# A change to a kernel

A Trainium2 kernel in raw Bass. Each change is traced through the code before it is run; then its result is given, and at the end why.

## The inputs

From the reference program:

~~~python
D_MODEL = 1024
BATCH = 1
SEQ = 256
DEPTH = 2
N_MIXERS = 2
N_RWKV_LAYERS = (DEPTH + 1) // 2
N_DSA_LAYERS = DEPTH // 2
N_META = 16
D_FF = 2816
NORM_EPS = 1e-6
HEAD_DIM = 64
ROPE_DIM = HEAD_DIM // 4
ROPE_THETA = 500000.0
RWKV_HEADS = D_MODEL // HEAD_DIM
D_DECAY_LORA = 64
D_AAA_LORA = 64
D_GATE_LORA = 160
RWKV_LN_EPS = 64e-5
ATT_HEADS = D_MODEL // HEAD_DIM
ATT_KV_HEADS = 4
ATT_GROUP = ATT_HEADS // ATT_KV_HEADS
IDX_HEADS = 8
IDX_DIM = 64
TOPK_MAX = 256
Q_BLOCK = 128
ATT_Q_W = ATT_HEADS * HEAD_DIM
ATT_KV_W = ATT_KV_HEADS * HEAD_DIM
IDX_Q_W = IDX_HEADS * IDX_DIM
ATT_SPLITS = (ATT_Q_W, ATT_Q_W + ATT_KV_W, ATT_Q_W + 2 * ATT_KV_W,
              ATT_Q_W + 2 * ATT_KV_W + IDX_Q_W, ATT_Q_W + 2 * ATT_KV_W + IDX_Q_W + IDX_DIM)
ATT_IN_W = ATT_Q_W + 2 * ATT_KV_W + IDX_Q_W + IDX_DIM + IDX_HEADS
DEPTH_2 = 1
HEAD_DIM_A = 64
N_HEADS_A = 8
WIDTH_A = N_HEADS_A * HEAD_DIM_A
DILATED_BRANCHES = ((128, 1), (512, 4), (2048, 16))
N_HEADS_B = 8
def setup_inputs(seed=0):
    out = dict(first_inputs(seed))
    for name, value in second_inputs(seed + 1).items():
        if name != "x":
            out[name + "_2"] = value
    return out
def setup_inputs(seed=0):
    import zlib
    import numpy as np
    out = dict(_drawn_inputs(seed))
    spreads = {}
    factors = {'rk_w1': 3.436,
     'rk_w2': 3.603,
     'rk_k_k': 3.227,
     'rk_lnx_g': 2.735,
     'at_q_g': 8.0,
     'at_k_g': 8.0,
     'norm_mix_g_2': 3.861,
     'qnorm_a_g_2': 8.0,
     'knorm_a_g_2': 7.873,
     'cq_norm_g_2': 8.0,
     'ckv_norm_g_2': 7.044,
     'qnorm_b_g_2': 8.0,
     'knorm_b_g_2': 8.0,
     'norm_ffn_g_2': 4.856}
    for name, (base, spread) in spreads.items():
        noise = np.random.default_rng([zlib.crc32(name.encode()), seed]).standard_normal(out[name].shape)
        drawn = base * np.exp(spread * noise) if base else spread * noise
        out[name] = __import__('jax').numpy.asarray(drawn.astype(out[name].dtype))
    for name, factor in factors.items():
        out[name] = (out[name] * factor).astype(out[name].dtype)
    return out
~~~

## The kernel

This version passes the check below. Parts that the changes do not touch are left out, as marked.

~~~python
import math
from contextlib import ExitStack, contextmanager
import numpy as np
import concourse.bass as bass
from concourse import mybir
F32 = mybir.dt.float32
F32R = mybir.dt.float32r
I32 = mybir.dt.int32
ALU = mybir.AluOpType
ACT = mybir.ActivationFunctionType
AX = mybir.AxisListType
D = 1024
KC = D // 128
META = 16
SEQ = 256
T = META + SEQ
# ... lines 17 to 25 left out
CH = 32
NCH = 9
NB = 3
TP = NB * BLK
# ... lines 30 to 46 left out
U0, G0, UN, GN, UW = {}, {}, {}, {}, {}
_u = _g = 0
for _name, _n, _m, _w in STAGES:
    U0[_name], G0[_name], UN[_name], GN[_name], UW[_name] = _u, _g, _n, _m, _w
# ... lines 51 to 58 left out
VEC = {}
# ... lines 60 to 64 left out
    VEC[_name] = _c
    _c += _n
NVEC = _c
# ... lines 68 to 138 left out
class Link:
    def __init__(self, eng, sem):
        self.eng, self.sem, self.n, self.i, self.per = eng, sem, 0, None, 0
    def value(self):
        return self.n if self.i is None else self.i * self.per + self.n
    def do(self, ins):
        ins.then_inc(self.sem, 1)
        self.n += 1
    def sync(self):
        self.eng.wait_ge(self.sem, self.value())
    def __call__(self, ins):
        self.do(ins)
        self.sync()
    @contextmanager
    def loop(self, times, per):
        first = self.n
        with self.eng.Fori(0, times) as i:
            self.i, self.per = i, per
            yield i
            assert self.n - first == per, f"steps {self.n - first}, not {per}"
        self.i = None
        self.n = first + per * times
# ... lines 161 to 175 left out
X0, XM0 = {}, {}
_x = _m = 0
for _name, _n in SPLITS:
    X0[_name], XM0[_name] = _x, _m
# ... lines 180 to 187 left out
def build(nc, t):
    ctx = ExitStack()
    with ctx:
# ... lines 191 to 200 left out
        def sem(name):
            return ctx.enter_context(nc.semaphore(name))
# ... lines 203 to 208 left out
        ident = keep("ident", [128, 128])
        ones = keep("ones", [128, 128])
        bo64 = keep("bo64", [128, 128])
        sel = keep("sel", [128, 88])
        vec = keep("vec", [128, NVEC])
        ss = keep("ss", [128, T])
        rstd = keep("rstd", [128, T])
# ... lines 216 to 218 left out
        xh, xl = [None, None], [None, None]
        xh[0] = xr("xh0", [128, KC, T], F32R)
        xl[0] = xr("xl0", [128, KC, T], F32R)
        after_x0 = xr.here
        xh[1] = xr("xh1", [128, KC, T], F32R)
        xl[1] = xr("xl1", [128, KC, T], F32R)
# ... lines 225 to 232 left out
        sq = ff("sq", [128, 2, 2, T])
        xg = ff("xg", [128, 2, 2, T])
# ... lines 235 to 255 left out
        R_ = rk("R_", [128, KC, TP])
# ... lines 257 to 276 left out
        L_ = QQ = [sc(f"L{e}", [96, TP]) for e in range(4)]
        LT = [sc(f"LT{e}", [96, TP]) for e in range(4)]
        xx_at = sc.here
        XX = [sc(f"XX{e}", [96, TP]) for e in range(4)]
# ... lines 281 to 311 left out
        b2 = Region(after_x1)
        qka = b2("qka", [128, 8, SEQ])
        vat = b2("vat", [128, 2, 512])
        craw = b2("craw", [128, 8, SEQ])
        krope = b2("krope", [128, SEQ])
        cxf_at = b2.here
        qkb = b2("qkb", [96, 16, SEQ])
        vbt = b2("vbt", [128, 2, 512])
        bias = b2("bias", [128, 8, 256])
# ... lines 321 to 326 stand in the diff
        ang = b2("ang", [128, SEQ])
        red = b2("red", [128, SEQ])
        freq = b2("freq", [128, 2])
        distt = b2("distt", [33, 384])
        relb = b2("relb", [33, 8, 128])
        bt = b2("bt", [128, 2, SEQ])
        cvr = b2("cvr", [128, 2, SEQ])
        csq = Region(cxf_at + 4 * 8 * SEQ)("csq", [128, 8, SEQ])
        cxf = Region(cxf_at)("cxf", [128, 8, SEQ])
        attn_at = max(ds_.here, b2.here)
        an = Region(attn_at)
        biasw = Region(attn_at)("biasw", [128, 8, 384])
# ... lines 339 to 350 left out
        PS = ctx.enter_context(nc.psum_tensor("PS", [128, 8, 512], F32))
# ... lines 352 to 358 left out
        s_unit = sem("unit_used")
        s_free = sem("group_drained")
        s_xm = sem("x_made")
        s_xh = sem("x_high")
        s_x = sem("x_low")
        s_sq = sem("squared")
        s_ssa = sem("squares_added")
        s_nmm = sem("norm_summed")
        s_var = sem("mean_square")
        s_std = sem("root")
        s_gate = sem("gate_scaled")
        s_sig = sem("gate_sigmoid")
# ... lines 371 to 379 stand in the diff
        s_bc = sem("last_block_tables_arrived")
        s_tanh, s_ghs = sem("tanh_done"), sem("gate_lora_sigmoid")
        s_lhd, s_lhh, s_lhl = sem("lora_drained"), sem("lora_high"), sem("lora_low")
        s_ghd, s_ghh, s_ghl = sem("gate_lora_drained"), sem("gate_lora_high"), sem("gate_lora_low")
        s_part = sem("part_of_unit")
# ... lines 385 to 393 left out
        s_gm, s_gr = sem("gram_product"), sem("gram_masked")
# ... lines 395 to 411 left out
        s_csq, s_css, s_cnm, s_cv, s_cst = (sem("latent_squared"), sem("latent_squares_added"),
                                            sem("latent_summed"), sem("latent_var"), sem("latent_root"))
        s_ang, s_sin = sem("angles"), sem("sines")
        s_bwm, s_bw, s_bst, s_bld = (sem("bias_rows_product"), sem("bias_rows"), sem("bias_stored"),
# ... lines 416 to 419 left out
        after = {"f0": None, "f1": "f2", "f2": None, "f3": None}
        gain = {"f0": norm_col(0, 0), "f1": norm_col(0, 2), "f2": norm_col(1, 0), "f3": norm_col(1, 2)}
# ... lines 422 to 424 left out
        def bank(G):
            return 2 * (G % 2)
        def mask(k):
            return masks[0:BLK, k, :].unsqueeze(1).broadcast_to([BLK, NB, BLK])
        def blocks(x):
            return x.rearrange("p (b t) -> p b t", b=NB)
        block = ctx.enter_context(nc.Block())
        @block.sync
# ... lines 433 to 441 stand in the diff
                    for u in us:
                        U = u0 + u
                        arrived, split = val(16 * (U // RAW), i, 16), val(2 * (U - RAW + 1), i, 8)
                        s = src[u] if i is None else src[bass.ds(i * 4 + u, 1)].rearrange("o p w -> (o p) w")
                        if i is not None:
                            sp.reg_mov(r_arrived, arrived)
                            sp.reg_mov(r_split, split)
                            arrived, split = r_arrived, r_split
                        if name == "rk_o" and u == 3:
                            sp.wait_ge(s_yc, KC)
                        if U >= RAW:
                            sp.wait_ge(s_raw[U % RAW], arrived)
                            sp.wait_ge(s_lo, split)
                        sp.dma_start(raw[U % RAW][:, 0:w], s).then_inc(s_raw[U % RAW], 16)
                turns(link, UN[name], 4, 0, body, RAW - u0 if u0 < RAW else 0)
            for name, *_ in STAGES:
                load(name)
            sp.wait_ge(s_free, G0["b_ff2"] + 8)
            sp.dma_start(t["out"], outt[:, :, :]).then_inc(s_out, 16)
            sp.wait_ge(s_out, 16)
        @block.gpsimd
# ... lines 463 to 468 stand in the diff
                pool.wait_ge(s_bon, KC)
                for q in range(4):
                    for pp in range(2):
                        if q and pp == 0:
                            pool.wait_ge(s_yvm, 2 * q)
                        for n, (dst, src) in enumerate(((bh[pp], B_), (kh[pp], K_))):
                            ins = tt(dst[:, :].rearrange("p (n t) -> p n t", t=CH),
                                     src[:, 2 * q + pp, :].rearrange("p (n t) -> p n t", t=CH),
# ... lines 477 to 483 stand in the diff
                            pool.wait_ge(s_q, 16 * q + 4 * (lv - 1) + e + 1)
                            tt(blocks(LM[e][:, :]), blocks(LT[e][:, :]), mask(5 + lv), ALU.mult).then_inc(s_lm, 1)
            for name, n, _m, w in STAGES:
                u0 = U0[name]
                def body(us, i):
                    for u in us:
                        U = u0 + u
                        for q, part in enumerate(halves(w)):
                            pool.wait_ge(s_hi, val(2 * U + q + 1, i, 8))
                            if U >= SPL:
                                pool.wait_ge(s_unit, val(2 * (U - SPL) + q + 1, i, 8))
# ... lines 495 to 567 left out
        def _(pe):
            link = Link(pe, None)
            mm = nc.tensor.matmul
# ... lines 571 to 578 left out
            def norm_sum(name, n):
                pe.wait_ge(s_ssa, 8 * (N0[name] + 1))
                mm(PS[:, 6, 0:n], ones[:, :], ss[:, 0:n], start=True, stop=True).then_inc(s_nmm, 1)
            def project(name, n, b, x, norm=None, straight=0):
                def body(us, i):
                    for u in us:
                        U, G = U0[name] + u, G0[name] + u
                        for mi in range(2):
# ... lines 587 to 589 left out
                            for k in range(KC):
                                if x and u == 0 and mi == 0:
                                    pe.wait_ge(s_x, X0[x] + k + 1)
# ... lines 593 to 595 left out
                            last.then_inc(s_unit, 1)
# ... lines 597 to 604 left out
            def project_down(name, n, hh, hl, stride, nk, ready):
                half = nk // 2
                def body(ms, i):
                    for m in ms:
                        G = G0[name] + m
                        for part in range(2):
# ... lines 611 to 613 left out
                            for k in range(half):
# ... lines 615 to 622 left out
                                if k in (7, half - 1):
                                    last.then_inc(s_unit, 1)
# ... lines 625 to 871 left out
            for c in range(KC):
# ... lines 873 to 876 left out
                mm(PS[:, 4 + c % 2, 0:T], bo64[:, :], K_[:, c, 0:T], start=True, stop=True).then_inc(s_mum, 1)
# ... lines 878 to 893 left out
            for g in range(4):
# ... lines 895 to 901 left out
                last.then_inc(*((s_part, 1) if g < 3 else (s_unit, 2)))
# ... lines 903 to 914 left out
            last.then_inc(s_rcm, 1)
# ... lines 916 to 925 left out
            last.then_inc(s_unit, 2)
# ... lines 927 to 935 left out
            for b in range(2):
                nk = META + 128 * (b + 1)
                for hd in range(8):
# ... lines 939 to 942 left out
                    mm(PS[:, 2 + n % 2, 0:nk], rawq[r, 12 + hd // 2, META + 128 * b:META + 128 * b + 128],
# ... lines 944 to 948 left out
            swiglu("f3")
            project("b_qa", SEQ, 0, "b", norm="b")
            project("b_ka", SEQ, 0, "b")
            pe.wait_ge(s_free, G0["b_qa"] + 1)
            for j in range(2):
# ... lines 954 to 959 stand in the diff
                pe.wait_ge(s_free, G - 1)
                for j in range(2):
                    for k in range(KC):
                        last = products(PS[:, bank(G) + j, 0:256], weights(U, ALLR, slice(k * 256, k * 256 + 256)),
                                        (xh[0][:, k, j * 128:j * 128 + 128], xl[0][:, k, j * 128:j * 128 + 128]),
                                        k == 0, k == KC - 1, tokens=True)
                last.then_inc(s_unit, 2)
            project("b_cq", SEQ, 0, "b")
            project("b_ckv", SEQ, 0, "b")
            U, G = U0["b_tail"], G0["b_tail"]
            pe.wait_ge(s_lo, 2 * U + 2)
            pe.wait_ge(s_free, G - 1)
            for k in range(KC):
# ... lines 973 to 986 stand in the diff
                pe.wait_ge(s_free, G - 1)
                for mi in range(2):
                    for k in range(6):
                        if u == 0:
                            pe.wait_ge(s_x, X0["cq"] + k + 1)
                        c = k * 192 + mi * 96
# ... lines 993 to 998 stand in the diff
            for g in range(3):
                G = G0["b_ukv"] + g
                pe.wait_ge(s_free, G - 1)
                for mi in range(2):
                    for k in range(2):
                        if g < 2:
                            c = k * 1024 + (2 * g + mi) * 128
                            last = products(PS[:, bank(G) + mi, 0:SEQ], weights(U, ALLR, slice(c, c + 128)),
                                            (xh[1][:, 6 + k, 0:SEQ], xl[1][:, 6 + k, 0:SEQ]), k == 0, k == 1)
                        else:
                            c = k * 1024 + 512
                            tb = slice(mi * 128, mi * 128 + 128)
                            last = products(PS[:, bank(G) + mi, 0:512], weights(U, ALLR, slice(c, c + 512)),
                                            (xh[1][:, 6 + k, tb], xl[1][:, 6 + k, tb]), k == 0, k == 1, tokens=True)
                last.then_inc(*((s_part, 1) if g < 2 else (s_unit, 2)))
            pe.wait_ge(s_free, G0["b_ukv"] + 3)
# ... lines 1015 to 1029 left out
        def _(dve):
            v = nc.vector
            step = Link(dve, s_dve)
            def col(c, rows=slice(0, 128)):
                return vec[rows, c:c + 1]
            def low(dst, src, high, signal):
                v.tensor_tensor(dst, src, high.bitcast(F32), ALU.subtract).then_inc(signal, 1)
            def rms(name, n):
                dve.wait_ge(s_nmm, N0[name] + 1)
                v.tensor_scalar(rstd[:, 0:n], PS[:, 6, 0:n], 1 / D, EPS, ALU.mult, ALU.add).then_inc(s_var, 1)
# ... lines 1040 to 1043 left out
            def add_squares(name, tile, src, n, i=None, per=2):
                v.tensor_tensor(ss[:, 0:n], ss[:, 0:n], src, ALU.add).then_inc(s_ssa, 1)
                dve.wait_ge(s_ssa, val(8 * N0[name] + tile + 1, i, per))
            def swiglu(f):
                n, name, hb = tok[f], f + "_in", HB[f]
                def first(u, i):
                    U, G = U0[name] + u, G0[name] + u
                    dve.wait_ge(s_unit, val(2 * U + 1, i, 8))
                    v.tensor_tensor(gate[:, u % 2, 0:n], PS[:, bank(G), 0:n], rstd[:, 0:n], ALU.mult).then_inc(s_gate, 1)
                    dve.wait_ge(s_unit, val(2 * U + 2, i, 8))
                    v.tensor_tensor(upg[:, u % 2, 0:n], PS[:, bank(G) + 1, 0:n], rstd[:, 0:n], ALU.mult).then_inc(s_free, 1)
# ... lines 1055 to 1079 left out
            def residual(name, n, w, units, factor, norm, g, split):
                groups, per = 8 // w, 4 if w == 2 else 2
                def add(j, i):
                    U, G = U0[name] + units * (j + 1) - 1, G0[name] + j
                    dve.wait_ge(s_unit, val(2 * (U + 1), i, 2 * per * units))
# ... lines 1085 to 1093 left out
                    for q in range(w):
                        m = j * w + q
                        if i is None:
                            v.tensor_scalar(xg[:, j % 2, q, 0:n], hv(n, m)[:, 0, :], col(g + m), None, ALU.mult).then_inc(s_xm, 1)
                        else:
                            v.tensor_scalar(xg[:, j % 2, q, 0:n], h[:, bass.ds(i * per + m, 1), T - n:T].rearrange("p o n -> p (o n)"),
                                            vec[:, bass.ds(i * per + (g + m), 1)], None, ALU.mult).then_inc(s_xm, 1)
                def after_act(j, i):
                    dve.wait_ge(s_sq, val(Q0[norm] + j + 1, i, per))
# ... lines 1103 to 1106 left out
                    for q in range(w):
                        m = j * w + q
                        dve.wait_ge(s_xh, val(X0[split] + m + 1, i, per))
# ... lines 1110 to 1120 left out
            def split_input(name, b, made, n, chunks=range(KC), at0=0):
                for k in chunks:
                    dve.wait_ge(s_xh, X0[name] + k - at0 + 1)
                    low(xl[b][:, k, 0:n], made(k), xh[b][:, k, 0:n], s_x)
            def head_norms(which):
# ... lines 1126 to 1132 left out
                for g in groups(which):
                    n, o = tiles[g[0]]["n"], hinv[g[3] % 2]
                    dve.wait_ge(s_hroot, g[3] + 1)
                    v.reciprocal(o[0:g[2], 0:n], o[0:g[2], 0:n]).then_inc(s_hi_, 1)
# ... lines 1137 to 1156 left out
            def attention(which):
                jobs, j0 = JOBS[which]
                for j in range(len(jobs) + 4):
# ... lines 1160 to 1165 left out
                        step(v.tensor_tensor_reduce(lg[:, c % 2, 0:nk], PS[:, j % 2, 0:nk], x["add"], x["scale"],
                                                    NEG * 100, ALU.add, ALU.max, amx[:, c:c + 1]))
# ... lines 1168 to 1177 left out
                    if 0 <= j - 4 < len(jobs):
                        x, c = jobs[j - 4], j0 + j - 4
                        r = slice(64 * (x["head"] % 2), 64 * (x["head"] % 2) + 64)
                        o = slice(128 * x["b"], 128 * x["b"] + 128)
                        dve.wait_ge(s_oh, c + 1)
                        low(xl[1][r, x["head"] // 2, o], PS[r, 4 + c % 2, 0:128], xh[1][r, x["head"] // 2, o], s_ol)
            def drain2(name, u, dst, rows=slice(0, 128), n=T):
                U, G = U0[name] + u, G0[name] + u
                dve.wait_ge(s_unit, 2 * (U + 1))
                v.tensor_copy(dst, PS[rows, bank(G):bank(G) + 2, 0:n]).then_inc(s_free, 1)
            def drain_normed(name, u, dst, n):
                U, G = U0[name] + u, G0[name] + u
                dve.wait_ge(s_unit, 2 * (U + 1))
                v.tensor_tensor(dst, PS[:, bank(G):bank(G) + 2, 0:n],
                                rstd[:, 0:n].unsqueeze(1).broadcast_to([128, 2, n]), ALU.mult).then_inc(s_free, 1)
# ... lines 1193 to 1209 stand in the diff
            rms("rk", T)
            for c in range(KC):
                step.do(v.scalar_tensor_tensor(hn[:, c, :], h[:, c, :], col(norm_col(0, 1) + c), rstd[:, :],
                                               ALU.mult, ALU.mult))
            step.sync()
            step.do(v.tensor_tensor(xx[:, :, 1:T], hn[:, :, 0:T - 1], hn[:, :, 1:T], ALU.subtract))
            step(v.tensor_scalar(xx[:, :, 0:1], hn[:, :, 0:1], -1.0, None, ALU.mult))
            def mix(s, which):
                if s:
                    dve.wait_ge(s_x, X0[f"m{s}"])
                for c in range(KC):
                    v.scalar_tensor_tensor(xmf[:, c, :], xx[:, c, :], col(VEC["rk_mix"] + 8 * which + c), hn[:, c, :],
                                           ALU.mult, ALU.add).then_inc(s_xm, 1)
                if s >= 2:
                    dve.wait_ge(s_unit, 2 * U0[("rk_k", "rk_v", "lora_wa", "lora_g")[s - 2]])
# ... lines 1225 to 1230 left out
            for u in range(4):
                drain2("rk_r", u, R_[:, 2 * u:2 * u + 2, 0:T])
            mix(2, 3)
            for u in range(4):
                drain2("rk_k", u, K_[:, 2 * u:2 * u + 2, 0:T])
            mix(3, 1)
            for u in range(4):
                drain2("rk_v", u, V_[:, 2 * u:2 * u + 2, 0:T])
            mix(4, 4)
            U, G = U0["lora_wa"], G0["lora_wa"]
            dve.wait_ge(s_unit, 2 * (U + 1))
            v.tensor_copy(lh[0:64, :], PS[0:64, bank(G), 0:T]).then_inc(s_lhd, 1)
            v.tensor_copy(lh[64:128, :], PS[64:128, bank(G) + 1, 0:T]).then_inc(s_free, 1)
# ... lines 1244 to 1247 left out
            dve.wait_ge(s_unit, 2 * (U + 1))
            v.tensor_copy(gh[:, :, :], PS[0:80, bank(G):bank(G) + 2, 0:T]).then_inc(s_free, 1)
# ... lines 1250 to 1254 left out
            for m in range(KC):
# ... lines 1256 to 1258 left out
                else:
                    dve.wait_ge(s_unit, 2 * (U0["wa2"] + 1))
                v.tensor_scalar(W_[:, m, 0:T], PS[:, bank(G), 0:T], col(VEC["w0"] + m), None, ALU.add).then_inc(s_wa, 1)
                v.tensor_scalar(a_g[:, m, :], PS[:, bank(G) + 1, 0:T], col(VEC["a0"] + m), None, ALU.add).then_inc(s_free, 1)
            for c in range(KC):
                v.tensor_scalar(A_[:, c, 0:T], K_[:, c, 0:T], col(VEC["k_k"] + c), None, ALU.mult).then_inc(s_kk, 1)
# ... lines 1265 to 1269 left out
            v.reciprocal(kden[:, :], kden[:, :]).then_inc(s_kki, 1)
# ... lines 1271 to 1297 left out
            for half in range(2):
                for q in (2 * half, 2 * half + 1):
                    c0 = 2 * q
                    for pp in range(2):
                        for n, dst in enumerate((ktok[pp], vtok[pp])):
                            dve.wait_ge(s_tr, 4 * (c0 + pp) + 3 + n)
                            v.tensor_copy(dst[:, :, :], PS[0:BLK, 4 * pp + 2 + n, 0:384].rearrange("p (b f) -> p b f", b=NB)
                                          ).then_inc(s_tkd, 1)
                    for n in range(20):
                        e, ty = n // 5, n % 5
                        dst = (LT[e][:, :], L_[e][:, :], lak[e][:, :], mrb[:, 4 * (q % 2) + e, :], mrk[e][:, :])[ty]
                        dve.wait_ge(s_gm, 20 * q + n + 1)
                        v.tensor_tensor(blocks(dst), blocks(PS[0:BLK, n % 8, 0:TP]), mask((0, 1, 0, 2, 2)[ty]),
# ... lines 1311 to 1319 stand in the diff
                            dve.wait_ge(s_xt, 16 * q + 4 * lv + e + 1)
                            if lv < 3:
                                step.do(v.tensor_tensor(XX[e][:, :], XX[e][:, :], PS[0:BLK, 4 + e, 0:TP], ALU.add))
                            v.tensor_tensor(XT[e][:, :], XT[e][:, :], PS[0:BLK, e, 0:TP], ALU.add).then_inc(s_xd, 1)
                    for pp in range(2):
# ... lines 1325 to 1331 left out
                q4 = slice(4 * half, 4 * half + 4)
# ... lines 1333 to 1372 left out
            v.reciprocal(kden[:, :], kden[:, :]).then_inc(s_gni, 1)
            for m in range(4):
                dve.wait_ge(s_gnb, m + 1)
                for n in range(2):
                    c = 2 * m + n
                    ins = v.scalar_tensor_tensor(R_[:, c, 0:T], R_[:, c, 0:T], col(VEC["lnx_g"] + c),
                                                 PS[:, 4 + 2 * (m % 2) + n, 0:T], ALU.mult, ALU.mult)
                    if n:
                        ins.then_inc(s_gnd, 1)
# ... lines 1382 to 1386 left out
            for g in range(4):
# ... lines 1388 to 1390 left out
                else:
                    dve.wait_ge(s_unit, 2 * (U0["g2"] + 1))
# ... lines 1393 to 1402 left out
            for name, c0 in (("at_q", 0), ("at_k", 8), ("at_qi", 12), ("at_tail", 16)):
                for u in range(UN[name]):
                    drain_normed(name, u, rawq[:, c0 + 2 * u:c0 + 2 * u + 2, :], T)
            dve.wait_ge(s_rcm, 1)
            step(v.tensor_copy(rcol_a[0:BLK, :, :], PS[0:BLK, 6, 0:12].rearrange("p (j c) -> p j c", c=4)))
            U, G = U0["at_v"], G0["at_v"]
            dve.wait_ge(s_unit, 2 * (U + 1))
            for j in range(NB):
                kn = min(BLK, T - BLK * j)
                ins = v.tensor_scalar(vt[0:kn, j, :], PS[0:kn, bank(G) + j // 2, (j % 2) * 256:(j % 2) * 256 + 256],
                                      rcol_a[0:kn, j, 0:1], None, ALU.mult)
                ins.then_inc(s_free if j == 2 else s_dve, 1)
# ... lines 1415 to 1422 left out
            for b in range(2):
                nk = META + 128 * (b + 1)
                for hd in range(8):
                    n = b * 8 + hd
                    dve.wait_ge(s_rl, n + 1)
                    if hd == 0:
                        ins = v.tensor_scalar(score[:, b, 0:nk], rel[:, n % 2, 0:nk], wit[:, b, 0:1], None, ALU.mult)
                    else:
                        ins = v.scalar_tensor_tensor(score[:, b, 0:nk], rel[:, n % 2, 0:nk], wit[:, b, hd:hd + 1],
                                                     score[:, b, 0:nk], ALU.mult, ALU.add)
                    ins.then_inc(s_ra, 1)
                    dve.wait_ge(s_ra, n + 1)
            for b in range(2):
                nk = META + 128 * (b + 1)
                step(v.tensor_tensor(taken[0][:, b, 0:nk], score[:, b, 0:nk], cap[:, b, 0:nk], ALU.min))
                for rnd in range(TOPK // 8):
                    src, dst = taken[rnd % 2][:, b, 0:nk], taken[(rnd + 1) % 2][:, b, 0:nk]
# ... lines 1440 to 1450 left out
            for u in range(2):
                drain_normed("b_qa", u, qka[:, 2 * u:2 * u + 2, :], SEQ)
            dve.wait_ge(s_bc, 96)
            step(v.tensor_copy(posf[:, :], posi[:, :]))
            step(v.tensor_scalar(ang[:, :], posf[:, :], freq[:, 0:1], None, ALU.mult))
            for n, (turn, shift) in enumerate(((0.25, math.pi / 2), (0.0, 0.0))):
# ... lines 1457 to 1459 left out
                step(v.scalar_tensor_tensor(red[:, :], posf[:, :], -C1, ang[:, :], ALU.mult, ALU.add))
                for part in (C2, C3):
                    step(v.scalar_tensor_tensor(red[:, :], posf[:, :], -part, red[:, :], ALU.mult, ALU.add))
                step(v.tensor_scalar(red[:, :], red[:, :], shift, PI, ALU.add, ALU.min))
# ... lines 1464 to 1469 stand in the diff
                U, G = U0["b_va"] + u, G0["b_va"] + u
                dve.wait_ge(s_unit, 2 * (U + 1))
                for j in range(2):
                    ins = v.tensor_scalar(vat[:, j, u * 256:u * 256 + 256], PS[:, bank(G) + j, 0:256],
# ... lines 1474 to 1492 stand in the diff
                    ins = v.tensor_copy(bt[:, n, :], csq[:, k, :])
                else:
# ... lines 1495 to 1523 stand in the diff
            dve.wait_ge(s_bld, 128)
            attention("b")
            dve.wait_ge(s_ol, 64)
            residual("b_o", SEQ, 2, 1, 1.0, "ff", VEC["norm_ffn"], "ff")
            def ff1(us, i):
                us = list(us)
                def tail(u):
                    dve.wait_ge(s_hf2, val(u + 1, i, 4))
                    o = slice(2 * u * SEQ, 2 * u * SEQ + 2 * SEQ) if i is None else bass.ds(i * (8 * SEQ) + 2 * u * SEQ, 2 * SEQ)
                    low(hid2_l[:, o], hidf2[:, u % 2, :, :].rearrange("p m n -> p (m n)"), hid2_h[:, o], s_hlo2)
                for k, u in enumerate(us):
                    U, G = U0["b_ff1"] + u, G0["b_ff1"] + u
                    dve.wait_ge(s_unit, val(2 * (U + 1), i, 8))
# ... lines 1537 to 1547 left out
            for m in range(KC):
                U, G = U0["b_ff2"] + 2 * m + 1, G0["b_ff2"] + m
                dve.wait_ge(s_unit, 2 * (U + 1))
                v.tensor_tensor(outt[:, m, :], PS[:, bank(G), 0:SEQ], hv(SEQ, m)[:, 0, :], ALU.add).then_inc(s_free, 1)
        @block.scalar
        def _(act):
# ... lines 1554 to 1556 left out
            def f(out, in_, func, **kw):
                return a.activation(out, in_, func, **kw)
            def hi(U, i=None, k=4, w=None):
                if U >= UNITS:
                    return
                w = widths[U] if w is None else w
                act.wait_ge(s_raw[U % RAW], val(16 * (U // RAW + 1), i, 4 * k))
                for q, part in enumerate(halves(w)):
                    if U >= SPL:
                        act.wait_ge(s_unit, val(2 * (U - SPL) + q + 1, i, 2 * k))
                    f(whi[U % SPL][:, part], raw[U % RAW][:, part], ACT.Copy).then_inc(s_hi, 1)
            def ahead(name, norm=None, n=T):
                for u in range(UN[name]):
                    hi(U0[name] + u + 1)
                    if u == 0 and norm:
                        root(norm, n)
            def last_width(name, u):
                return max(UW[name], widths[U0[name] + UN[name]])
            def root(name, n):
                act.wait_ge(s_var, N0[name] + 1)
                f(rstd[:, 0:n], rstd[:, 0:n], ACT.Sqrt).then_inc(s_std, 1)
            def swiglu_in(fn):
                n, name, hb = tok[fn], fn + "_in", HB[fn]
                def high(u, i):
                    act.wait_ge(s_hid, val(hb + u + 1, i, 4))
                    o = slice(u * T, u * T + n) if i is None else bass.ds(i * (4 * T) + u * T, n)
                    f(hid_h[:, o], hidf[:, u % 2, 0:n], ACT.Copy).then_inc(s_hhi, 1)
# ... lines 1584 to 1596 left out
            def residual(name, n, w, units, norm, split):
                per = 4 if w == 2 else 2
                def after_add(j, i):
                    act.wait_ge(s_free, val(G0[name] + j + 1, i, per))
                    x = hv(n, j * w, j * w + w) if i is None else h[:, bass.ds(i * per + j, 1), T - n:T]
                    f(sq[:, j % 2, 0:w, 0:n], x, ACT.Square).then_inc(s_sq, 1)
                    for q in range(w if split else 0):
                        m = j * w + q
                        act.wait_ge(s_xm, val(XM0[split] + m + 1, i, per))
                        o = slice(m, m + 1) if i is None else bass.ds(i * per + m, 1)
                        f(xh[0][:, o, 0:n].rearrange("p o n -> p (o n)"), xg[:, j % 2, q, 0:n], ACT.Copy).then_inc(s_xh, 1)
# ... lines 1608 to 1620 left out
            def split_input(name, b, made, n, chunks=range(KC)):
                for k in chunks:
                    act.wait_ge(s_xm, XM0[name] + k + 1)
                    f(xh[b][:, k, 0:n], made(k), ACT.Copy).then_inc(s_xh, 1)
# ... lines 1625 to 1637 left out
            def attention(which):
                jobs, j0 = JOBS[which]
                for j in range(len(jobs) + 4):
# ... lines 1641 to 1648 left out
                    if 0 <= j - 2 < len(jobs):
# ... lines 1650 to 1654 left out
                        if which == "at":
                            short = x["v"][-1][2]
                            f(pts[0:BLK, c % 2, 0:nv - 1, :], PS[0:BLK, 2 + c % 2, 0:(nv - 1) * 128].rearrange(
                                "p (n q) -> p n q", q=128), ACT.Copy).then_inc(s_act, 1)
                            step.n += 1
                            f(pts[0:short, c % 2, nv - 1, :], PS[0:short, 2 + c % 2, (nv - 1) * 128:nv * 128],
                              ACT.Copy).then_inc(s_pte, 1)
                        else:
                            f(pts[:, c % 2, 0:nv, :], PS[:, 2 + c % 2, 0:nv * 128].rearrange("p (n q) -> p n q", q=128),
                              ACT.Copy).then_inc(s_pte, 1)
                    if 0 <= j - 3 < len(jobs):
                        x, c = jobs[j - 3], j0 + j - 3
                        r = slice(64 * (x["head"] % 2), 64 * (x["head"] % 2) + 64)
# ... lines 1668 to 1682 stand in the diff
            def mixed(s):
                if s >= 2:
                    act.wait_ge(s_unit, 2 * U0[("rk_k", "rk_v", "lora_wa", "lora_g")[s - 2]])
                split_input(f"m{s}", s % 2, lambda k: xmf[:, k, :], T)
            mixed(0)
            mixed(1)
            ahead("rk_r")
            mixed(2)
            ahead("rk_k")
            mixed(3)
            ahead("rk_v")
# ... lines 1694 to 1698 left out
            f(lh_h[:, :], lh[:, :], ACT.Copy).then_inc(s_lhh, 1)
# ... lines 1700 to 1703 left out
            f(gh_h[:, :, :], gh[:, :, :], ACT.Copy).then_inc(s_ghh, 1)
# ... lines 1705 to 1716 left out
            for q in range(4):
                c0 = 2 * q
                for pp in range(2):
                    p = 2 * (q % 2) + pp
                    for n, dst in enumerate((atok[pp][:, :, :], btok[:, :, p * 128:p * 128 + 128])):
                        act.wait_ge(s_tr, 4 * (c0 + pp) + n + 1)
                        f(dst, PS[0:BLK, 4 * pp + n, 0:384].rearrange("p (b f) -> p b f", b=NB), ACT.Copy).then_inc(s_tka, 1)
                for lv in range(4):
                    for e in range(4):
                        act.wait_ge(s_q, 16 * q + 4 * lv + e + 1)
                        f(QQ[e][:, :], PS[0:BLK, e, 0:TP], ACT.Copy).then_inc(s_qc, 1)
                for pp in range(2):
                    act.wait_ge(s_p1, c0 + pp + 1)
                    f(p1[pp][:, :, :], PS[0:BLK, pp, 0:384].rearrange("p (b f) -> p b f", b=NB), ACT.Copy).then_inc(s_p1c, 1)
                for pp in range(2):
                    act.wait_ge(s_ztm, c0 + pp + 1)
                    f(A_[:, c0 + pp, :], PS[:, 2 + pp, 0:TP], ACT.Copy).then_inc(s_zt, 1)
                for pp in range(2):
                    p = 2 * (q % 2) + pp
                    act.wait_ge(s_gvm, c0 + pp + 1)
                    f(GV[:, :, p * 64:p * 64 + 64].rearrange("q (b j) i -> q j b i", j=3),
                      PS[:, 3 * pp:3 * pp + 3, 0:192].rearrange("q j (b i) -> q j b i", i=64),
                      ACT.Copy).then_inc(s_gv, 1)
# ... lines 1740 to 1745 left out
            for k in range(KC):
                act.wait_ge(s_free, G0["g2"] + k // 2 + 1)
                f(xh[1][:, k, :], V_[:, k, 0:T], ACT.Copy).then_inc(s_xh, 1)
# ... lines 1749 to 1753 left out
            for dst, name in ((rot_a[:, :], "rot_a"), (cs_a[:, :, :], "cs_a"), (cap[:, :, :], "cap")):
                src = t[name] if name == "rot_a" else t[name].rearrange("p (c n) -> p c n", c=2)
                act.dma_start(dst, src).then_inc(s_dsc, 16)
# ... lines 1757 to 1771 left out
            for dst, name in ((causal, "causal"), (rot_b, "rot_b"), (freq, "freq"), (distt, "dist")):
                act.dma_start(dst[:, :], t[name]).then_inc(s_bc, 16)
            act.dma_start(relb[:, :, :], t["relb"]).then_inc(s_bc, 16)
            act.dma_start(posi[:, :], t["pos"].broadcast_to([128, SEQ])).then_inc(s_bc, 16)
            ahead("b_qa", "b", SEQ)
            ahead("b_ka")
# ... lines 1778 to 1798 stand in the diff
            for hd in range(8):
                act.dma_start(bias[:, hd, :], skewed[:, hd * 384:hd * 384 + 256]).then_inc(s_bld, 16)
            act.wait_ge(s_free, G0["b_ukv"] + 3)
            head_norms("b")
            attention("b")
            residual("b_o", SEQ, 2, 1, "ff", "ff")
            def ff1(us, i):
                for u in us:
                    hi(U0["b_ff1"] + u + 1, i, 4, 2048)
# ... lines 1808 to 1880 left out
def kernel(**inputs):
# ... lines 1882 to 1889 left out
    t["rows"] = nc.dram_tensor("bias_rows_scratch", [128 * 8 * 384], F32, kind="Internal").ap()
# ... lines 1891 to 1894 left out
~~~

## The check

Each version is built for the chip and then run in the instruction-level simulator with its race detector on. The run must end, and the outputs must be finite and agree with the reference within bounds. A version can fail by a data race, a semaphore race, a deadlock, NaN or inf, wrong values, a read of memory that it has not written, or a refusal by the build. The simulator fills memory that was never written with NaN and refuses most reads of bytes that still belong to an earlier tile.

## Change 1, to the kernel above

~~~diff
--- before.py
+++ after.py
@@ -321,6 +321,7 @@
         causal = b2("causal", [128, 256])
         rot_b = b2("rot_b", [128, 96])
         cs_b = b2("cs_b", [128, 2, SEQ])
+        rcol_c = b2("rcol_c", [128, 2, 4])
         rcol_b = b2("rcol_b", [128, 2, 4])
         posi = b2("posi", [128, SEQ], I32)
         posf = b2("posf", [128, SEQ])
@@ -371,9 +372,10 @@
         s_hid = sem("hidden_made")
         s_hhi = sem("hidden_high")
         s_hlo = sem("hidden_low")
+        s_cinv = sem("latent_inverse")
         s_rcm = sem("token_rms_in_rows")
         s_dve, s_act, s_pool = sem("dve_step"), sem("act_step"), sem("pool_step")
-        s_h0 = sem("h_arrived")
+        s_h = [sem(f"h_arrived{i}") for i in range(2)]
         s_const = sem("constants_arrived")
         s_rkc = sem("scan_masks_arrived")
         s_dsc = sem("dsa_tables_arrived")
@@ -433,9 +435,6 @@
         def _(sp):
             link = Link(sp, None)
             r_arrived, r_split = sp.alloc_register("arrived"), sp.alloc_register("split")
-            sp.dma_start(h[:, :, :], t["h0"]).then_inc(s_h0, 16)
-            for dst, name in ((ident, "ident"), (ones, "ones"), (bo64, "bo64"), (sel, "sel"), (vec, "vec")):
-                sp.dma_start(dst[:, :], t[name]).then_inc(s_const, 16)
             def load(name):
                 src, w, u0 = t["w_" + name], UW[name], U0[name]
                 def body(us, i):
@@ -463,6 +462,7 @@
         def _(pool):
             link = Link(pool, None)
             def scan_part():
+                step = Link(pool, s_pool)
                 tt = nc.gpsimd.tensor_tensor
                 pool.wait_ge(s_lo, 2 * (U0["g2"] + 1))
                 pool.wait_ge(s_rkc, 16)
@@ -477,7 +477,9 @@
                                      wend[:, 2 * q + pp, :].unsqueeze(2).broadcast_to([128, NCH, CH]), ALU.mult)
                             ins.then_inc(s_bk, 1)
                     for e in range(4):
-                        pool.wait_ge(s_gr, 20 * q + 5 * e + 1)
+                        pool.wait_ge(s_gr, 20 * q + 5 * e + 2)
+                        step(tt(blocks(XX[e][:, :]), blocks(L_[e][:, :]), mask(3), ALU.mult))
+                        step.do(tt(blocks(XX[e][:, :]), blocks(XX[e][:, :]), mask(9), ALU.add))
                         tt(blocks(LM[e][:, :]), blocks(LT[e][:, :]), mask(5), ALU.mult).then_inc(s_lm, 1)
                     for lv in range(1, 4):
                         for e in range(4):
@@ -954,6 +956,11 @@
                 last = mm(PS[:, 6, 4 * j:4 * j + 4], rstd[:, j * 128:j * 128 + 128], ident[:, 0:4],
                           start=True, stop=True)
             last.then_inc(s_rcm, 1)
+            pe.wait_ge(s_bc, 96)
+            for hd in range(8):
+                if hd >= 2:
+                    pe.wait_ge(s_bw, hd - 1)
+                mm(PS[:, 4 + hd % 2, 0:384], relb[:, hd, :], distt[:, :], start=True, stop=True).then_inc(s_bwm, 1)
             for u in range(2):
                 U, G = U0["b_va"] + u, G0["b_va"] + u
                 pe.wait_ge(s_lo, 2 * U + 2)
@@ -973,14 +980,10 @@
                 last = products(PS[:, bank(G), 0:SEQ], weights(U, ALLR, slice(k * 128, k * 128 + 128)),
                                 (xh[0][:, k, 0:SEQ], xl[0][:, k, 0:SEQ]), k == 0, k == KC - 1)
             last.then_inc(s_unit, 2)
-            pe.wait_ge(s_bc, 96)
-            for hd in range(8):
-                if hd >= 2:
-                    pe.wait_ge(s_bw, hd - 1)
-                mm(PS[:, 4 + hd % 2, 0:384], relb[:, hd, :], distt[:, :], start=True, stop=True).then_inc(s_bwm, 1)
-            for n, need in enumerate((6, 8)):
-                pe.wait_ge(s_css, need)
+            def latent_sum(n):
+                pe.wait_ge(s_css, (6, 8)[n])
                 mm(PS[:, 6 + n, 0:SEQ], ones[:, :], bt[:, n, :], start=True, stop=True).then_inc(s_cnm, 1)
+            latent_sum(0)
             for u in range(4):
                 U, G = U0["b_uq"] + u, G0["b_uq"] + u
                 pe.wait_ge(s_lo, 2 * U + 2)
@@ -993,6 +996,13 @@
                         last = products(PS[0:96, bank(G) + mi, 0:SEQ], weights(U, ALLR, slice(c, c + 96)),
                                         (xh[1][:, k, 0:SEQ], xl[1][:, k, 0:SEQ]), k == 0, k == 5)
                 last.then_inc(s_unit, 2)
+                if u == 0:
+                    latent_sum(1)
+            pe.wait_ge(s_cinv, 2)
+            for j in range(2):
+                last = mm(PS[:, 6, 4 * j:4 * j + 4], cvr[:, 1, j * 128:j * 128 + 128], ident[:, 0:4],
+                          start=True, stop=True)
+            last.then_inc(s_rcm, 1)
             U = U0["b_ukv"]
             pe.wait_ge(s_lo, 2 * U + 2)
             pe.wait_ge(s_x, X0["ckv"] + 2)
@@ -1193,17 +1203,18 @@
             step(v.memset(epsc[:, :], 0.0))
             start_sum()
             dve.wait_ge(s_const, 80)
-            dve.wait_ge(s_h0, 16)
-            for j in range(4):
-                for q in range(2):
-                    m = 2 * j + q
-                    if j >= 2:
-                        dve.wait_ge(s_xh, m - 3)
-                    v.tensor_scalar(xg[:, j % 2, q, :], h[:, m, :], col(gain["f0"] + m), None, ALU.mult).then_inc(s_xm, 1)
-                    dve.wait_ge(s_sq, m + 1)
-                    add_squares("f0", m, sq[:, m % 2, 0, :], T)
-                    dve.wait_ge(s_xh, m + 1)
-                    low(xl[0][:, m, :], xg[:, j % 2, q, :], xh[0][:, m, :], s_x)
+            for m in range(KC + 1):
+                if m in (0, 4):
+                    dve.wait_ge(s_h[m // 4], 16)
+                if m < KC:
+                    if m >= 4:
+                        dve.wait_ge(s_x, m - 3)
+                    v.tensor_scalar(xg[:, (m // 2) % 2, m % 2, :], h[:, m, :], col(gain["f0"] + m), None, ALU.mult).then_inc(s_xm, 1)
+                if m:
+                    dve.wait_ge(s_sq, m)
+                    add_squares("f0", m - 1, sq[:, (m - 1) % 2, 0, :], T)
+                    dve.wait_ge(s_xh, m)
+                    low(xl[0][:, m - 1, :], xg[:, ((m - 1) // 2) % 2, (m - 1) % 2, :], xh[0][:, m - 1, :], s_x)
             swiglu("f0")
             residual("f0_dn", T, 1, 2, 0.5, "rk", None, None)
             dve.wait_ge(s_ssa, 8 * N0["rk"] + 8)
@@ -1311,9 +1322,7 @@
                                         ALU.mult).then_inc(s_gr, 1)
                         if ty == 1:
                             dve.wait_ge(s_gr, 20 * q + n + 1)
-                            step.do(v.tensor_tensor(blocks(XX[e][:, :]), blocks(L_[e][:, :]), mask(3), ALU.mult))
                             step(v.tensor_tensor(blocks(XT[e][:, :]), blocks(LT[e][:, :]), mask(4), ALU.mult))
-                            step.do(v.tensor_tensor(blocks(XX[e][:, :]), blocks(XX[e][:, :]), mask(9), ALU.add))
                             v.tensor_tensor(blocks(XT[e][:, :]), blocks(XT[e][:, :]), mask(9), ALU.add).then_inc(s_xi, 1)
                     for lv in range(4):
                         for e in range(4):
@@ -1464,6 +1473,9 @@
                 v.tensor_scalar(cs_b[:, n, :], red[:, :], -PI, None, ALU.max).then_inc(s_ang, 1)
             for u in range(2):
                 drain_normed("b_ka", u, qka[:, 4 + 2 * u:6 + 2 * u, :], SEQ)
+            for hd in range(8):
+                dve.wait_ge(s_bwm, hd + 1)
+                v.tensor_copy(biasw[:, hd, :], PS[:, 4 + hd % 2, 0:384]).then_inc(s_bw, 1)
             dve.wait_ge(s_rcm, 2)
             step(v.tensor_copy(rcol_b[:, :, :], PS[:, 6, 0:8].rearrange("p (j c) -> p j c", c=4)))
             for u in range(2):
@@ -1474,19 +1486,10 @@
                                           rcol_b[:, j, 0:1], None, ALU.mult)
                     ins.then_inc(s_free if j else s_dve, 1)
                 step.n += 1
-            for u in range(3):
-                drain_normed("b_cq", u, craw[:, 2 * u:2 * u + 2, :], SEQ)
-            drain_normed("b_ckv", 0, craw[:, 6:8, :], SEQ)
-            U, G = U0["b_tail"], G0["b_tail"]
-            dve.wait_ge(s_unit, 2 * (U + 1))
-            v.tensor_tensor(krope[64:96, :], PS[64:96, bank(G), 0:SEQ], rstd[64:96, 0:SEQ], ALU.mult).then_inc(s_free, 1)
-            dve.wait_ge(s_free, G + 1)
-            for hd in range(8):
-                dve.wait_ge(s_bwm, hd + 1)
-                v.tensor_copy(biasw[:, hd, :], PS[:, 4 + hd % 2, 0:384]).then_inc(s_bw, 1)
-            dve.wait_ge(s_sin, 2)
-            step(v.tensor_scalar(cs_b[:, 1, :], cs_b[:, 1, :], freq[:, 1:2], None, ALU.mult))
-            for k in range(8):
+            def latent_in(k):
+                g = VEC["cq_g"] + k if k < 6 else VEC["ckv_g"] + k - 6
+                v.tensor_scalar(cxf[:, k, :], craw[:, k, :], col(g), None, ALU.mult).then_inc(s_xm, 1)
+            def latent_add(k):
                 dve.wait_ge(s_csq, k + 1)
                 n = 0 if k < 6 else 1
                 if k in (0, 6):
@@ -1495,29 +1498,62 @@
                     ins = v.tensor_tensor(bt[:, n, :], bt[:, n, :], csq[:, k, :], ALU.add)
                 ins.then_inc(s_css, 1)
                 dve.wait_ge(s_css, k + 1)
-            for n, width in enumerate((768, 256)):
+            def latent_low(k):
+                dve.wait_ge(s_xh, X0["cq"] + k + 1)
+                low(xl[1][:, k, 0:SEQ], cxf[:, k, :], xh[1][:, k, 0:SEQ], s_x)
+            def latent_root(n, width):
                 dve.wait_ge(s_cnm, n + 1)
                 v.tensor_scalar(cvr[:, n, :], PS[:, 6 + n, 0:SEQ], 1 / width, EPS, ALU.mult, ALU.add).then_inc(s_cv, 1)
-            dve.wait_ge(s_cst, 2)
-            step(v.reciprocal(cvr[:, :, :], cvr[:, :, :]))
-            for k in range(8):
-                g = VEC["cq_g"] + k if k < 6 else VEC["ckv_g"] + k - 6
-                v.scalar_tensor_tensor(cxf[:, k, :], craw[:, k, :], col(g), cvr[:, 0 if k < 6 else 1, :],
-                                       ALU.mult, ALU.mult).then_inc(s_xm, 1)
-            split_input("cq", 1, lambda k: cxf[:, k, :], SEQ, range(8))
+                dve.wait_ge(s_cst, n + 1)
+                v.reciprocal(cvr[:, n, :], cvr[:, n, :]).then_inc(s_cinv, 1)
+                dve.wait_ge(s_cinv, n + 1)
             for u in range(4):
-                drain2("b_uq", u, qkb[:, 2 * u:2 * u + 2, :], slice(0, 96), SEQ)
+                name, w = ("b_cq", u) if u < 3 else ("b_ckv", 0)
+                drain_normed(name, w, craw[:, 2 * u:2 * u + 2, :], SEQ)
+                dve.wait_ge(s_free, G0["b_cq"] + u + 1)
+                latent_in(2 * u)
+                latent_in(2 * u + 1)
+                if u:
+                    for k in (2 * u - 2, 2 * u - 1):
+                        latent_low(k)
+                        latent_add(k)
+            latent_low(6)
+            latent_low(7)
+            U, G = U0["b_tail"], G0["b_tail"]
+            dve.wait_ge(s_unit, 2 * (U + 1))
+            v.tensor_tensor(krope[64:96, :], PS[64:96, bank(G), 0:SEQ], rstd[64:96, 0:SEQ], ALU.mult).then_inc(s_free, 1)
+            latent_add(6)
+            latent_add(7)
+            dve.wait_ge(s_sin, 2)
+            step(v.tensor_scalar(cs_b[:, 1, :], cs_b[:, 1, :], freq[:, 1:2], None, ALU.mult))
+            latent_root(0, 768)
+            for u in range(4):
+                U, G = U0["b_uq"] + u, G0["b_uq"] + u
+                dve.wait_ge(s_unit, 2 * (U + 1))
+                v.tensor_tensor(qkb[:, 2 * u:2 * u + 2, :], PS[0:96, bank(G):bank(G) + 2, 0:SEQ],
+                                cvr[0:96, 0:1, :].broadcast_to([96, 2, SEQ]), ALU.mult).then_inc(s_free, 1)
+                if u == 0:
+                    latent_root(1, 256)
             for hd in range(8):
                 step.do(v.tensor_copy(qkb[64:96, 8 + hd, :], krope[64:96, :]))
+            dve.wait_ge(s_rcm, 3)
+            step(v.tensor_copy(rcol_c[:, :, :], PS[:, 6, 0:8].rearrange("p (j c) -> p j c", c=4)))
             for g in range(2):
                 G = G0["b_ukv"] + g
                 dve.wait_ge(s_part, 10 + g + 1)
                 pair = qkb[0:64, 8 + 4 * g:12 + 4 * g, :].rearrange("p (a e) t -> p a e t", e=2)
-                step.do(v.tensor_copy(pair[:, :, 0, :], PS[0:64, bank(G):bank(G) + 2, 0:SEQ]))
-                v.tensor_copy(pair[:, :, 1, :], PS[64:128, bank(G):bank(G) + 2, 0:SEQ]).then_inc(s_free, 1)
+                for e in range(2):
+                    r = slice(64 * e, 64 * e + 64)
+                    ins = v.tensor_tensor(pair[:, :, e, :], PS[r, bank(G):bank(G) + 2, 0:SEQ],
+                                          cvr[r, 1:2, :].broadcast_to([64, 2, SEQ]), ALU.mult)
+                    ins.then_inc(s_free if e else s_dve, 1)
+                step.n += 1
             U, G = U0["b_ukv"], G0["b_ukv"] + 2
             dve.wait_ge(s_unit, 2 * (U + 1))
-            v.tensor_copy(vbt[:, :, :], PS[:, bank(G):bank(G) + 2, 0:512]).then_inc(s_free, 1)
+            for j in range(2):
+                ins = v.tensor_scalar(vbt[:, j, :], PS[:, bank(G) + j, 0:512], rcol_c[:, j, 0:1], None, ALU.mult)
+                ins.then_inc(s_free if j else s_dve, 1)
+            step.n += 1
             dve.wait_ge(s_free, G + 1)
             head_norms("b")
             dve.wait_ge(s_hsc, NT0["b"] + 12)
@@ -1668,15 +1704,23 @@
                         act.wait_ge(s_om, c + 1)
                         f(xh[1][r, x["head"] // 2, 128 * x["b"]:128 * x["b"] + 128], PS[r, 4 + c % 2, 0:128],
                           ACT.Copy).then_inc(s_oh, 1)
+            for m in (0, 4):
+                act.dma_start(h[:, m:m + 4, :], t["h0"][:, m:m + 4, :]).then_inc(s_h[m // 4], 16)
+                if m == 0:
+                    act.dma_start(vec[:, :], t["vec"]).then_inc(s_const, 16)
+            for dst, name in ((ones, "ones"), (ident, "ident"), (bo64, "bo64"), (sel, "sel")):
+                act.dma_start(dst[:, :], t[name]).then_inc(s_const, 16)
             act.dma_start(masks[:, :, :], t["scan"].rearrange("p (k s) -> p k s", s=BLK)).then_inc(s_rkc, 16)
-            hi(0)
-            act.wait_ge(s_h0, 16)
             for m in range(KC):
+                if m in (0, 4):
+                    act.wait_ge(s_h[m // 4], 16)
                 if m >= 2:
                     act.wait_ge(s_ssa, m - 1)
                 f(sq[:, m % 2, 0, :], h[:, m, :], ACT.Square).then_inc(s_sq, 1)
                 act.wait_ge(s_xm, m + 1)
                 f(xh[0][:, m, :], xg[:, (m // 2) % 2, m % 2, :], ACT.Copy).then_inc(s_xh, 1)
+                if m == 2:
+                    hi(0)
             swiglu_in("f0")
             residual("f0_dn", T, 1, 2, "rk", None)
             root("rk", T)
@@ -1778,21 +1822,29 @@
             for n in range(2):
                 act.wait_ge(s_ang, n + 1)
                 f(cs_b[:, n, :], cs_b[:, n, :], ACT.Sin).then_inc(s_sin, 1)
-            for name in ("b_va", "b_cq", "b_ckv", "b_tail"):
-                ahead(name)
-            for k in range(8):
-                if k == 0:
-                    act.wait_ge(s_free, G0["b_tail"] + 1)
+            ahead("b_va")
+            def latent(k):
+                if k % 2 == 0:
+                    act.wait_ge(s_free, G0["b_cq"] + k // 2 + 1)
                 f(csq[:, k, :], craw[:, k, :], ACT.Square).then_inc(s_csq, 1)
+                act.wait_ge(s_xm, XM0["cq"] + k + 1)
+                f(xh[1][:, k, 0:SEQ], cxf[:, k, :], ACT.Copy).then_inc(s_xh, 1)
+            for u, U in enumerate((U0["b_cq"] + 1, U0["b_cq"] + 2, U0["b_ckv"], U0["b_tail"], U0["b_uq"])):
+                hi(U)
+                if u:
+                    latent(2 * u - 2)
+                    latent(2 * u - 1)
             for n in range(2):
                 act.wait_ge(s_cv, n + 1)
                 f(cvr[:, n, :], cvr[:, n, :], ACT.Sqrt).then_inc(s_cst, 1)
-            split_input("cq", 1, lambda k: cxf[:, k, :], SEQ, range(8))
+                if n == 0:
+                    hi(U0["b_uq"] + 1)
             act.wait_ge(s_bw, 8)
             act.dma_start(t["rows"].rearrange("(p w) -> p w", p=128), biasw[:, :, :].rearrange("p h x -> p (h x)")
                           ).then_inc(s_bst, 16)
-            for name in ("b_uq", "b_ukv"):
-                ahead(name)
+            for u in range(1, 4):
+                hi(U0["b_uq"] + u + 1)
+            ahead("b_ukv")
             act.wait_ge(s_bst, 16)
             pitch = 8 * 384 - 1
             skewed = t["rows"][127:127 + 128 * pitch].rearrange("(p w) -> p w", w=pitch)
~~~

### Trace

1. Hunks, in order.
 - `rcol_c` [128,2,4] joins region b2 (32 bytes per partition, after `cxf_at`).
 - Semaphores: `s_cinv` is new and `s_h0` becomes `s_h[0..1]`.
 - SP loses the `h0` and constant loads.
 - Pool gains `step` on `s_pool`, builds XX, and waits one `s_gr` higher.
 - PE bias products (banks 4, 5) move before `b_va`; latent sums (banks 6, 7) are split around `b_uq` unit 0; a third `s_rcm` product goes into bank 6.
 - DVE: pipelined first loop; XX setup removed; `biasw` copies moved; the latent path reordered with normalisation after the projection.
 - ACT: start-up DMAs, `hi(0)` moved, `latent(k)` interleaved with `hi`.

2. Start-up counts. `s_h[0]` and `s_h[1]` each get one DMA of 16. `s_const` gets vec plus ones, ident, bo64, sel: 5 × 16 = 80, and DVE waits 80. Both DVE and ACT wait `s_h[m // 4]` at m = 0 and 4, so each half of h has landed before it is read. Only the full count is used, which is what the Trainium skill's DMA page on bandwidth and descriptors requires.

3. First DVE loop.
 - m=0: writes xg(0,0), `s_xm`=1.
 - m=1: writes xg(0,1), waits `s_sq` 1, adds sq[0], waits `s_xh` 1, low 0.
 - m=4: rewrites xg(0,0) after `s_x` ≥ 1 (low 0); ACT's read ended at `s_xh` 1, already waited.
 - m=7: waits `s_x` ≥ 4, covering low 3 from the same slot.
 - m=8: only the tail for chunk 7.
 
 ACT m=2 needs `s_ssa` 1, given in DVE's m=1, which needs square 0 and copy 0 only. At m=3, DVE needs `s_sq` 3 and `s_xh` 3, both issued before `hi(0)`. `hi(0)` waits on raw[0], whose load has no wait. No cycle here.

4. XX on Pool. Is L_ complete when read? Masked product n = 5e+1 raises `s_gr` to 20q+5e+2, exactly the new wait; LT is one earlier. `mask(9)` is added in place after `step(...)` has synced. The masks are covered by `s_rkc` 16.

5. Does PE or DVE see XX too soon? The mask(9) add has only `step.do`, but the LM product follows with `s_lm`. Each Q7 core takes instructions in order, and the LM completion needs all eight cores, so it implies the XX add. The PE lines are left out; LM cannot be used without its `s_lm` wait. DVE updates XX after `s_xt`, which is behind that PE work. Reuse for q+1: DVE waited `s_xt` up to 16q+16 before raising `s_gr` for q+1, so earlier PE reads are done, and DVE's last XX update precedes that `s_gr` increment in its FIFO. ACT overwrites QQ (the same bytes as L_) only after `s_q`, itself behind `s_lm`. Whether another Link counts on `s_pool` is in left-out lines.

6. XT on DVE keeps its `step(...)` sync between the mask(4) product and the mask(9) add. Removing the two XX operations takes away no wait XT needs.

7. Bias products. `s_bc` 96 is six DMAs (causal, rot_b, freq, distt, relb, posi). For hd=2, PE waits `s_bw` ≥ 1; for hd=7, ≥ 6, meaning copy 5 from bank 5 is done. DVE reaches the copies after draining `b_ka`, which PE finished earlier. Projection groups use banks 0 to 3, so no bank is shared. `biasw` lies at `attn_at`, at or past the ends of b2 and ds_. ACT still waits `s_bw` 8 before the store.

8. ACT/DVE/PE interleave. `ahead("b_va")` ends at `hi(b_cq)`. The list then gives b_cq+1, b_cq+2, b_ckv, b_tail, b_uq; `hi(b_uq+1)` sits after the first root, then b_uq+2, +3, +4 (= b_ukv): none is missed or doubled. With two split slots (SPL's value is left out), `hi(b_cq+2)` needs only b_cq unit 0 finished. `latent(0)` needs `s_free` of b_cq and `s_xm`; DVE gives both at u=0 without waiting on ACT's latent work. At u=1 DVE drains first, then waits for copy 0. At u=3, `latent_low(4)` needs `hi(b_tail)`, which needs b_cq+2 done; PE did that. `latent_low(6)` follows `hi(b_uq)`, which needs b_ckv done; that needs b_cq+1 drained, already so. No wait points back.

9. Latent sums. Six adds raise `s_css` to 6, then 8 before root 0. PE sums bt[0] into bank 6; the earlier rcol_b read of bank 6 precedes those adds on DVE and was synced. Root: `s_cv` 1, ACT `s_cst` 1, reciprocal, `s_cinv` 1. PE then does b_uq unit 0 and sum 1 into bank 7; root 1 follows the unit 0 drain. ACT issues `hi(b_uq+1)` before waiting `s_cv` 2. PE's column product waits `s_cinv` 2, so bank 6 has been read by then. It raises `s_rcm` to 3 (one, two, three in the order of the groups), and DVE waits 3.

10. Aliases. qkb is 16 × 1024 bytes from `cxf_at`; cxf covers its chunks 0-7 and csq 8-15. The first qkb drain comes after `latent_low(7)`, which waited every ACT copy, and after `latent_root(0)` waits on `s_cinv`, raised later than the last low on the same FIFO. csq was last read by `latent_add(7)`, synced on `s_css` 8. xh[1] is now filled during b_cq; PE reads xh[0] there.

11. The removed `dve.wait_ge(s_free, G + 1)` after krope: is its later read ordered? PE's b_uq unit 1 waits `s_free` through the tail group, and DVE waits that unit before copying krope. That closes it.

12. Values. q = W(g·c)·r, with r per token on the free axis. k uses cvr on rows r, and PS and cvr start at the same partition (0 or 64). For v, tokens are rows: the product with ident[:,0:4] gives cvr[c, token] in column c, and all cvr rows are equal because `ones` sums over partitions. rcol_c[:, j, 0:1] is thus the token factor. The two-input products have one PSUM tensor and one SBUF tensor, as VectorE allows. `step.n += 1` matches one `s_dve` per g and one for v. `s_xm` still rises by 8 and `s_xh`, `s_x` by 8, so later offsets hold.

13. Space grows by 32 bytes at most and two semaphores; the total cannot be formed.

14. No fault found. The riskiest new access is PE and DVE using XX built on Pool; the `.then_inc(s_lm, 1)` on the following LM product closes it, subject to the left-out PE lines. The version is expected to pass.

Verdict before the run: it passes the check (chance of passing: 84 in 100).

### Result

The version passed the check.

## Why change 1 passed

A near version failed with a semaphore race:

~~~text
SemaphoreRace: Activation (I-15407) waits for semaphore $126 h_arrived >= 16, which can be met by Activation (I-15398) (incremented it to 16) and also by Activation (I-15400) (incremented it to 32): on hardware the wait may pass after either.
~~~

From that version to this one:

~~~diff
--- before.py
+++ after.py
@@ -376,5 +376,5 @@
         s_rcm = sem("token_rms_in_rows")
         s_dve, s_act, s_pool = sem("dve_step"), sem("act_step"), sem("pool_step")
-        s_h0 = sem("h_arrived")
+        s_h = [sem(f"h_arrived{i}") for i in range(2)]
         s_const = sem("constants_arrived")
         s_rkc = sem("scan_masks_arrived")
@@ -1206,5 +1206,5 @@
             for m in range(KC + 1):
                 if m in (0, 4):
-                    dve.wait_ge(s_h0, 4 * m + 16)
+                    dve.wait_ge(s_h[m // 4], 16)
                 if m < KC:
                     if m >= 4:
@@ -1706,5 +1706,5 @@
                           ACT.Copy).then_inc(s_oh, 1)
             for m in (0, 4):
-                act.dma_start(h[:, m:m + 4, :], t["h0"][:, m:m + 4, :]).then_inc(s_h0, 16)
+                act.dma_start(h[:, m:m + 4, :], t["h0"][:, m:m + 4, :]).then_inc(s_h[m // 4], 16)
                 if m == 0:
                     act.dma_start(vec[:, :], t["vec"]).then_inc(s_const, 16)
@@ -1714,5 +1714,5 @@
             for m in range(KC):
                 if m in (0, 4):
-                    act.wait_ge(s_h0, 4 * m + 16)
+                    act.wait_ge(s_h[m // 4], 16)
                 if m >= 2:
                     act.wait_ge(s_ssa, m - 1)
~~~

The easiest place to break is the split load of `h`. `act.dma_start(h[:, m:m + 4, :], ...)` runs twice, with nothing ordering the two transfers, and both ACT and DVE begin on the first half. In the passing version each half has its own semaphore: `.then_inc(s_h[m // 4], 16)` and `wait_ge(s_h[m // 4], 16)`. Each receives exactly one increment of 16, so 16 can only mean that this half has landed.

The near version put both loads on `s_h0` and waited for `4 * m + 16`, that is 16 at m = 0 and 32 at m = 4. The message names the first of these: an Activation wait for `h_arrived >= 16`, which I-15398 can meet and also I-15400. The two instructions are likely the two loads of `h`.

The rule is in the message and in the Trainium skill's page on DMA bandwidth and descriptors. A DMA's 16 is the sum of up to 16 engines that finish independently, so two DMAs in flight on one semaphore can reach 16 before the first has fully landed. The page asks for one semaphore per in-flight slot. `s_const` also collects five DMAs, but `dve.wait_ge(s_const, 80)` waits for their full sum, which no subset can reach.

On a chip. No chip run of this version is shown, and a pass in the simulator leaves that open.

The trace in hindsight. The forecast was right. Step 2 decided it: it notes that each half of `h` has its own semaphore, with one DMA of 16, and that `s_const` is awaited only at 5 × 16 = 80. It rests this on the full count and does not spell out that a shared semaphore would fail at 16. Step 5 rested on left-out PE lines and on unseen uses of `s_pool`, and step 8 on the unprinted value of SPL; the pass shows that the checker found no fault there. The cycles that steps 3, 8 and 9 looked for did not occur, and the values reasoned out in step 12 agreed with the reference.

To carry over. When one load is split into several DMAs that are in flight together and consumers start on the first piece, check that each piece has its own semaphore, or that every wait asks for the sum of all increments that are ordered neither after the wait nor after the increments it counts.
